# A change to a kernel

A Trainium2 kernel in Tile. Each change is traced through the code before it is run; then its result is given, and at the end why.

## The inputs

From the reference program:

~~~python
D_MODEL = 2048
BATCH = 1
SEQ = 512
DEPTH = 1
CHUNK = 64
D_MIX = D_MODEL
D_CONV = D_MIX // 2
CONV_GROUPS = 8
CONV_WIDTH = 3
D_GLA_V = D_MIX - D_CONV
GLA_HEADS = 4
GLA_DV = D_GLA_V // GLA_HEADS
GLA_DK = GLA_DV // 2
D_GLA_K = GLA_HEADS * GLA_DK
GATE_RANK = 16
GATE_NORMALIZER = 16.0
D_FF = 4 * D_MODEL
EPS = 1e-6
IN_SIZES = (D_CONV, D_CONV, D_CONV, D_GLA_K, D_GLA_K, D_GLA_V, D_GLA_V, GATE_RANK)
D_IN = sum(IN_SIZES)
kernel_name = "hymba_conv_gla_sqrelu_block"
_drawn_inputs = setup_inputs
def setup_inputs(seed: int = 0) -> dict:
    key = jax.random.key(seed)
    ks = jax.random.split(key, 14)
    f32 = jnp.float32
    nrm = lambda k, shape, s: jax.random.normal(k, shape, f32) * s
    gain = lambda k, shape: 1.0 + 0.02 * jax.random.normal(k, shape, f32)
    return {
        "x": jax.random.normal(ks[0], (BATCH, SEQ, D_MODEL), f32),
        "norm1_g": gain(ks[1], (DEPTH, D_MODEL)),
        "w_in": nrm(ks[2], (DEPTH, D_MODEL, D_IN), D_MODEL ** -0.5),
        "w_gate_up": nrm(ks[3], (DEPTH, GATE_RANK, D_GLA_K), GATE_RANK ** -0.5),
        "b_gate": nrm(ks[4], (DEPTH, D_GLA_K), 0.1),
        "conv_w": nrm(ks[5], (DEPTH, D_CONV, CONV_WIDTH), CONV_WIDTH ** -0.5),
        "conv_norm_g": gain(ks[6], (DEPTH, D_CONV)),
        "gla_norm_g": gain(ks[7], (DEPTH, GLA_DV)),
        "w_out": nrm(ks[8], (DEPTH, D_MIX, D_MODEL), D_MIX ** -0.5),
        "norm2_g": gain(ks[9], (DEPTH, D_MODEL)),
        "w_ff1": nrm(ks[10], (DEPTH, D_MODEL, D_FF), D_MODEL ** -0.5),
        "w_ff2": nrm(ks[11], (DEPTH, D_FF, D_MODEL), D_FF ** -0.5),
        "norm_f_g": gain(ks[12], (D_MODEL,)),
    }
def setup_inputs(seed=0):
    import zlib
    import numpy as np
    out = dict(_drawn_inputs(seed))
    spreads = {}
    factors = {'b_gate': 3.608,
     'conv_norm_g': 4.672,
     'gla_norm_g': 7.89,
     'norm2_g': 3.511,
     'norm_f_g': 2.913}
    for name, (base, spread) in spreads.items():
        noise = np.random.default_rng([zlib.crc32(name.encode()), seed]).standard_normal(out[name].shape)
        drawn = base * np.exp(spread * noise) if base else spread * noise
        out[name] = __import__('jax').numpy.asarray(drawn.astype(out[name].dtype))
    for name, factor in factors.items():
        out[name] = (out[name] * factor).astype(out[name].dtype)
    return out
~~~

## The kernel

This version passes the check below. Parts that the changes do not touch are left out, as marked.

~~~python
from contextlib import ExitStack
import concourse.bass as bass
import concourse.tile as tile
from concourse import mybir
from concourse.masks import make_identity
from concourse._compat import with_exitstack
F32 = mybir.dt.float32
F32R = mybir.dt.float32r
AF = mybir.ActivationFunctionType
ALU = mybir.AluOpType
PSUM = bass.MemoryType.PSUM
P = 128
SEQ = 512
D = 2048
NT = SEQ // P
KT = D // P
D_CONV = 1024
NG = 8
HEADS = 4
DK = 128
DV = 256
CHUNK = 64
NCHUNK = SEQ // CHUNK
RANK = 16
D_FF = 4 * D
EPS = 1e-6
UNIT = 1056
HALF = SEQ // 2
NPAIR = D_FF // (2 * P)
FORMS = (1, 5, 7, 3, 6, 2, 4)
RAWS = 4
ORDERS = ((1, 3, 2, 5, 7, 6, 4), (1, 6, 5, 3, 7, 2, 4))
NCB = 6
# ... lines 34 to 38 left out
):
    nc = tc.nc
    V, S, T, G = nc.vector, nc.scalar, nc.tensor, nc.gpsimd
    const = ctx.enter_context(tc.tile_pool(name="const", bufs=1))
    act = ctx.enter_context(tc.tile_pool(name="act", bufs=1))
    wp = ctx.enter_context(tc.tile_pool(name="wp", bufs=2))
    front = ctx.enter_context(ExitStack())
    ps = front.enter_context(tc.tile_pool(name="ps", bufs=1, space=PSUM))
    def bank(name, tag="mm"):
        return ps.tile([P, 512], F32, name=name, tag=tag, bufs={"mm": 4, "aux": 2, "one": 2}[tag])
    def const_tile(name, shape, dt=F32):
        return const.tile(shape, dt, name=name, tag=name)
    def unit(src, n, name, pieces=1, before=None):
        raw = wp.tile([P, UNIT], F32, name=f"raw_{name}", tag="raw", bufs=RAWS)
        hi = wp.tile([P, UNIT], F32R, name=f"hi_{name}", tag="hi", bufs=3)
        lo = wp.tile([P, UNIT], F32R, name=f"lo_{name}", tag="lo", bufs=3)
        m = n // pieces
        for p in range(pieces):
            c = slice(p * m, (p + 1) * m)
            if before:
                before(p)
            nc.sync.dma_start(raw[:, c], src[:, c])
            S.copy(hi[:, c], raw[:, c])
            V.tensor_tensor(out=lo[:, c], in0=raw[:, c], in1=hi[:, c].bitcast(F32), op=ALU.subtract)
        return hi, lo
    def mm3(dst, l, r, start, stop):
        T.matmul(dst, l[0], r[0], start=start, stop=False)
        T.matmul(dst, l[0], r[1], start=False, stop=False)
        T.matmul(dst, l[1], r[0], start=False, stop=stop)
    def slot(name, i, shape):
        return act.tile(shape, F32R, name=name, tag=f"s{i}")
    pair_tiles = {}
    def parts(name, kt):
        if kt % 2 == 0 or (name, kt // 2) not in pair_tiles:
            pair_tiles[name, kt // 2] = [
                slot(f"{name}{p}_{kt // 2}", kt // 2 + 8 * n, [P, 2, SEQ]) for n, p in enumerate("hl")
            ]
        return [t[:, kt % 2, :] for t in pair_tiles[name, kt // 2]]
    def split_scaled(src, g, name, kt):
        hi, lo = parts(name, kt)
        S.activation(hi, src, AF.Copy, scale=g)
        V.scalar_tensor_tensor(out=lo, in0=src, scalar=g, in1=hi.bitcast(F32), op0=ALU.mult, op1=ALU.subtract)
        return hi, lo
    def split(src, name, kt, into=None):
        hi, lo = into or parts(name, kt)
        S.copy(hi, src)
        V.tensor_tensor(out=lo, in0=src, in1=hi.bitcast(F32), op=ALU.subtract)
        return hi, lo
    def rsqrt_of(dst, a, pool, name):
        t = pool.tile(list(a.shape), F32, name=f"t_{name}", tag=f"rs_t{a.shape[1]}", bufs=1)
# ... lines 89 to 97 left out
        V.scalar_tensor_tensor(out=t, in0=dst, scalar=-0.5, in1=dst, op0=ALU.mult, op1=ALU.mult)
        V.tensor_tensor(out=t, in0=t, in1=a, op=ALU.mult)
        V.scalar_tensor_tensor(out=dst, in0=t, scalar=1.5, in1=dst, op0=ALU.add, op1=ALU.mult)
    def sum_parts(dst, w, hl):
        T.matmul(dst, w, hl[0], start=True, stop=False)
        T.matmul(dst, w, hl[1], start=False, stop=True)
    def mean_eps(a, ss, n):
        V.tensor_scalar(out=a, in0=ss, scalar1=1.0 / n, scalar2=EPS, op0=ALU.mult, op1=ALU.add)
# ... lines 106 to 109 left out
    S.activation(warm, warm, AF.Copy, scale=warm)
    ident = const_tile("ident", [P, P])
    make_identity(nc, ident)
    g2t = const_tile("g2t", [P, KT])
# ... lines 114 to 120 left out
    r1 = const_tile("r1", [P, NT])
    r1b = const_tile("r1b", [P, SEQ])
# ... lines 123 to 138 left out
    V.memset(block[CHUNK:, 1:2], 1.0 / 16.0)
    def feature_major(wsrc, src, name, hook=None):
        b = bank(f"fm_{name}")
        for kt in range(KT):
            if kt % 8 == 0:
                h, l = unit(wsrc[:, kt * P : (kt + 8) * P], 1024, f"{name}_{kt}")
            c = slice(kt % 8 * P, (kt % 8 + 1) * P)
            mm3(b, (h[:, c], l[:, c]), src[kt], kt == 0, kt == KT - 1)
            if hook:
                hook(kt)
        return b
    def token_major(src, wsrc, w0, nunit, ncol, ktu, name, put, hook=None, before=None, ready=()):
        bs = [bank(f"tm_{name}{i}") for i in range(NT)]
        last = nunit * ktu - 1
        for j in range(nunit):
            if j < len(ready):
                h, l = ready[j]
            else:
                h, l = unit(wsrc[w0 + j], ktu * ncol, f"{name}_{j}", *((2, before) if before and j == 0 else ()))
            for i in range(NT):
                t = slice(i * P, (i + 1) * P)
                for m in range(ktu):
                    kt = j * ktu + m
                    c = slice(m * ncol, (m + 1) * ncol)
                    mm3(bs[i][:, :ncol], (src[kt][0][:, t], src[kt][1][:, t]), (h[:, c], l[:, c]), kt == 0, kt == last)
            if hook:
                hook(j)
        for i in range(NT):
            put(i, bs[i])
    sums = []
    def load_quarters(src, i0, n, name):
        raws = []
        for q in range(4):
            raw = wp.tile([P, UNIT], F32, name=f"raw_{name}{q}", tag="raw", bufs=RAWS)
            nc.sync.dma_start(raw[:, :n], src[i0 + q])
            raws.append(raw[:, :n])
        return raws
    def split_w(src, n, name):
        hi = wp.tile([P, UNIT], F32R, name=f"hi_{name}", tag="hi", bufs=3)
        lo = wp.tile([P, UNIT], F32R, name=f"lo_{name}", tag="lo", bufs=3)
        S.copy(hi[:, :n], src)
        V.tensor_tensor(out=lo[:, :n], in0=src, in1=hi[:, :n].bitcast(F32), op=ALU.subtract)
        return hi, lo
    def plus(in0, in1, n, name, into=None):
        w = into
        if w is None:
            w = sums[-1].tile([P, 1024], F32, name=f"w_{name}", tag="w", bufs=2)[:, :n]
        V.tensor_tensor(out=w, in0=in0, in1=in1, op=ALU.add)
        return w
    def block_forms(src, i0, n, name):
        b12, b11, b21, b22 = load_quarters(src, i0, n, name)
        w = {}
        def parts_of(f):
            if f in (5, 6) and 1 not in w:
                w[1] = plus(b11, b12, n, f"{name}5")
                w["early"] = f == 6
            if f == 6:
                w[3] = plus(w[1], b21, n, f"{name}6", None if w["early"] else w[1])
            if f == 4:
                w[4] = plus(w[3], b22, n, f"{name}4", w[3])
            if f == 7:
                w[7] = plus(b11, b21, n, f"{name}7")
            v = {1: b12, 3: b21, 2: b22, 5: w.get(1), 6: w.get(3), 4: w.get(4), 7: w.get(7)}[f]
            return split_w(v, n, f"{name}{f}")
        return parts_of
    keep = front.enter_context(ExitStack())
    kp = keep.enter_context(tc.tile_pool(name="kp", bufs=1))
    kk = kp.tile([P, NT, 512], F32, name="kk", tag="kk")
    alow = kp.tile([P, NT, RANK], F32, name="alow", tag="alow")
    ss1 = kp.tile([P, NT, 2], F32, name="ss1", tag="ss1")
    a1 = kp.tile([P, NT], F32, name="a1", tag="a1")
    r1sq = kp.tile([P, NT], F32, name="r1sq", tag="r1sq")
    def along_free(dst, col, factor, name, pool):
        b = bank(f"{name}_ps", "one")
        d = None
        for i in range(NT + 1):
            if i:
                T.matmul(b[:, (i - 1) * P : i * P], onesg, d, start=True, stop=True)
            if i < NT:
                d = pool.tile([P, P], F32, name=f"{name}_d{i}", tag="diag", bufs=1)
                V.tensor_scalar_mul(d, ident, col[:, i : i + 1])
                yield
        S.activation(dst, b, AF.Copy, scale=factor)
# ... lines 222 to 226 left out
    w_ready = []
    yt = [None] * KT
    banks_taken = [0]
    def next_bank(name):
        tag = ("mm", "mm", "mm", "mm", "aux", "aux", "one", "one")[banks_taken[0] % 8]
        banks_taken[0] += 1
        return bank(name, tag)
    with tc.tile_pool(name="mb", bufs=1) as mb:
# ... lines 235 to 237 left out
        def x_pair(p):
            tag = ("b4", "b4", "w")[p % 3]
            xp[p] = mb.tile([P, 2, SEQ], F32, name=f"xt_{p}", tag=tag, bufs={"b4": 4, "w": 2}[tag])
            return xp[p]
        def load_u(p):
            part = x_pair(p)
            nc.sync.dma_start(part, x_t[:, 2 * p : 2 * p + 2, :])
            for m in range(2):
                S.activation(part[:, m, :], part[:, m, :], AF.Copy, scale=g1t[:, 2 * p + m : 2 * p + m + 1])
                u.append(parts("u", 2 * p + m))
            hi, lo = pair_tiles["u", p]
            S.copy(hi, part)
            V.tensor_tensor(out=lo, in0=part, in1=hi.bitcast(F32), op=ALU.subtract)
        def load_first(kt):
            part = (xp[kt // 2] if kt % 2 else x_pair(kt // 2))[:, kt % 2, :]
            nc.sync.dma_start(part, x_t[:, kt, :])
            S.activation(part, part, AF.Copy, scale=g1t[:, kt : kt + 1])
            u.append(split(part, "u", kt))
        def u_forms(p):
            b = xp[p].rearrange("p a (b c) -> p (a b) c", b=2)
            t75, t63 = (
                mb.tile([P, 2, HALF], F32, name=f"uf{n}_{p}", tag=("q", "t", "x", "v")[p % 2 * 2 + n]) for n in range(2)
# ... lines 260 to 265 left out
            hi, lo = (mb.tile([P, 4, HALF], F32R, name=f"U{q}{p}", tag=f"U{q}{p}") for q in "hl")
# ... lines 267 to 303 left out
        def norm1():
            for i in range(NT):
                for c in range(2):
                    xi = mb.tile([P, D // 2], F32, name=f"x_{i}{c}", tag="b4", bufs=4)
                    nc.gpsimd.dma_start(xi, x[i * P : (i + 1) * P, c * (D // 2) : (c + 1) * (D // 2)])
                    S.activation(xi, xi, AF.Square, accum_out=ss1[:, i, c : c + 1])
                    yield
            V.tensor_reduce(out=a1, in_=ss1, op=ALU.add, axis=mybir.AxisListType.X)
            mean_eps(a1, a1, D)
            rsqrt_of(r1, a1, mb, "r1")
            V.tensor_tensor(out=r1sq, in0=r1, in1=r1, op=ALU.mult)
            yield from along_free(r1b, r1, float(P), "r1b", mb)
        steps1 = norm1()
        def project_v(n):
            dst = {f: next_bank(f"v_{n}{f}") for f in ORDERS[1]}
            had = {}
            def value(f, name, in1, kind):
                t = mb.tile([P, 2, HALF], F32, name=f"{name}_{n}", tag=name)
                V.tensor_tensor(out=t, in0=dst[f].rearrange("p (a b) -> p a b", a=2), in1=in1, op=kind)
                had[name] = t
            def block(f, q, in1, kind):
                t = mb.tile([P, 2, HALF], F32, name=f"c{q}_{n}", tag="b4", bufs=4)
                V.tensor_tensor(out=t, in0=dst[f].rearrange("p (a b) -> p a b", a=2), in1=in1, op=kind)
                nc.gpsimd.dma_start(v_keep[2 * n + q % 2][:, q // 2 * 2 : q // 2 * 2 + 2, :], t)
            for grp in range(2):
                forms = block_forms(w_v, 4 * (2 * n + grp), 1024, f"v{n}{grp}")
                for f in ORDERS[grp]:
# ... lines 331 to 345 left out
                    if f == 1:
                        had["q"] = mb.tile([P, 2, HALF], F32, name=f"q_{n}", tag="q")
# ... lines 348 to 363 left out
        for _ in steps1:
            pass
        def feature_pair(g, name):
            forms = block_forms(w_pairs, 4 * g, 1024, name)
            def product(f, dst, start):
                hi, lo = forms(f)
                for p in range(KT // 2):
                    c = slice(p * P, (p + 1) * P)
                    sh, sl = uforms[p][f]
                    for m, (l, r) in enumerate(((hi, sh), (hi, sl), (lo, sh))):
                        T.matmul(
                            dst[:, :HALF], l[:, c], r, start=start and p == m == 0,
                            stop=p == KT // 2 - 1 and m == 2, skip_group_check=True,
                        )
            def half(tag):
                return mb.tile([P, HALF], F32, name=f"{tag}_{name}", tag=tag)
            ba, bc, bd, bb, be = (next_bank(f"{k}_{name}") for k in "acdbe")
            y = mb.tile([P, 2, SEQ], F32, name=f"y_{name}", tag="b4", bufs=4)
# ... lines 382 to 412 left out
    with tc.tile_pool(name="mix", bufs=1, reuse_waits="tile") as mix:
        def wide(name, tag, bufs=1):
            return mix.tile([P, NT, 512], F32, name=name, tag=tag, bufs=bufs)
        r1sb = mix.tile([P, SEQ], F32, name="r1sb", tag="r1sb")
        eab = mix.tile([P, SEQ], F32, name="eab", tag="eab")
        graw = mix.tile([96, 512], F32, name="graw", tag="cv")
        g3 = mix.tile([96, 512], F32R, name="g3", tag="ca")
        kd = [kk, wide("kk_odd", "kk2")]
        al3 = mix.tile([P, NT, 96], F32R, name="al3", tag="al3")
        alt = mix.tile([96, SEQ], F32R, name="alt", tag="up")
        dec_ps = bank("dec", "one")
        dec = mix.tile([P, HEADS * NCHUNK], F32, name="dec_s", tag="dec_s")
        def gate_alt():
            b = bank("altr", "aux")
            for i in range(NT):
                T.transpose(b[:96, i * P : (i + 1) * P], al3[:, i, :].bitcast(F32), ident)
            S.copy(alt, b[:96, :])
        mag = wide("mag", "og0")
        ls = wide("ls", "og1")
        def gate_in(i):
            b = bank(f"lg_{i}", "aux")
            T.matmul(b, alt[:, i * P : (i + 1) * P], g3, start=True, stop=True)
            S.activation(mag[:, i, :], b, AF.Abs)
            V.tensor_scalar_min(ls[:, i, :], b, 0.0)
        def gate_log():
            S.activation(mag, mag, AF.Exp, scale=-1.0)
            S.activation(mag, mag, AF.Ln, bias=1.0)
            V.tensor_tensor(out=ls, in0=ls, in1=mag, op=ALU.subtract)
        def gate_decay(i):
            hl = [mix.tile([P, 512], F32R, name=f"ls{p}_{i}", tag=f"{'hc'[i % 2]}{p}") for p in "hl"]
# ... lines 443 to 445 left out
            t = mix.tile([P, 512], F32, name=f"ge_{i}", tag="ha")
# ... lines 447 to 462 left out
        def load_head(h):
            vv = mix.tile([P, NT, DV], F32, name=f"vv_{h}", tag="vv", bufs=3)
            nc.gpsimd.dma_start(vv, v_keep[h])
            qt = mix.tile([P, SEQ], F32, name=f"q_{h}", tag="q", bufs=3)
            nc.gpsimd.dma_start(qt, q_keep[h // 2][:, h % 2, :])
            vq[h] = vv, qt
# ... lines 469 to 507 left out
        def gla(h):
# ... lines 509 to 513 left out
            for c in range(NCHUNK):
# ... lines 515 to 520 left out
                st = mix.tile([P, DV], F32, name=f"st_{c}{h}", tag="st", bufs=4)
# ... lines 522 to 536 left out
            sq = [mix.tile([P, SEQ], F32, name=f"osq_{h}{d}", tag=f"hs{d}") for d in range(2)]
# ... lines 538 to 540 left out
            hl = [mix.tile([P, SEQ], F32R, name=f"os{p}_{h}", tag=f"h{p}") for p in "hl"]
# ... lines 542 to 545 left out
            a = mix.tile([P, SEQ], F32, name=f"oa_{h}", tag="ha")
            V.scalar_tensor_tensor(out=a, in0=m, scalar=0.5 / DK, in1=eab, op0=ALU.mult, op1=ALU.add)
            rs = mix.tile([P, SEQ], F32, name=f"ors_{h}", tag="hs1")
            rsqrt_of(rs, a, mix, f"o{h}")
            for d in range(2):
                k = 2 * h + d
                g = og[k // 4][:, k % 4, :]
                t = mix.tile([P, SEQ], F32, name=f"oy_{k}", tag="hs0")
# ... lines 554 to 559 left out
        def conv(j, hook, hook_last):
            if j % 4 == 0:
                yraw.append(wide(f"y_{j}", "yr", bufs=2))
            if j < NCB:
                cb = mix.tile([P, SEQ], F32, name=f"cb_{j}", tag="cb", bufs=2)
# ... lines 565 to 567 left out
            cc = mix.tile([P, SEQ], F32, name=f"cc_{j}", tag="cc")
            V.tensor_tensor(out=cc, in0=b, in1=r1sb, op=ALU.mult)
            b = feature_major(w_feat[n + 1], u, f"ch{j}", hook)
            up = mix.tile([P, SEQ + 2], F32, name=f"up_{j}", tag="up")
            V.memset(up[:, 0:2], 0.0)
            V.tensor_tensor(out=up[:, 2:], in0=b, in1=cc, op=ALU.mult)
            cv = mix.tile([P, SEQ], F32, name=f"cv_{j}", tag="cv")
# ... lines 575 to 583 left out
            sq = mix.tile([P, SEQ], F32, name=f"csq_{j}", tag="cc")
            S.activation(sq, cv, AF.Square)
            hl = [mix.tile([P, SEQ], F32R, name=f"cs{p}_{j}", tag=f"c{p}") for p in "hl"]
            split(sq, None, None, hl)
            def norm():
                m = bank(f"cm_{j}", "one")
                sum_parts(m, onesr, hl)
                a = mix.tile([P, SEQ], F32, name=f"ca_{j}", tag="ca")
                V.tensor_tensor(out=a, in0=m, in1=eab, op=ALU.add)
                rs = mix.tile([P, SEQ], F32, name=f"crs_{j}", tag="up")
                rsqrt_of(rs, a, mix, f"c{j}")
                V.scalar_tensor_tensor(
                    out=yraw[j // 4][:, j % 4, :], in0=cv, scalar=cgt[:, j : j + 1], in1=rs,
                    op0=ALU.mult, op1=ALU.mult,
                )
            return norm
        def y_conv(j):
            yt[8 + j] = split(yraw[j // 4][:, j % 4, :], "y", 8 + j)
        def y_last(kt):
            if kt < 8:
                yt[kt] = split(og[kt // 4][:, kt % 4, :], "y", kt)
            elif kt < 15:
                y_conv(kt - 8)
            if kt in (5, 9):
                w_ready.append(unit(w_out[len(w_ready)], 1024, f"ready{kt}"))
        def all_steps():
            yield from gates()
            for h in range(HEADS):
                yield from gla(h)
                yield from (None,) * 6
        steps = all_steps()
        norm = None
        for j in range(NG):
            calls = [0]
            def hook(kt):
                if calls[0] == 18 and norm:
                    norm()
                calls[0] += 1
                next(steps, None)
# ... lines 623 to 633 left out
    sums.append(ctx.enter_context(tc.tile_pool(name="wt", bufs=1, reuse_waits="tile")))
    hf = ctx.enter_context(tc.tile_pool(name="hf", bufs=1))
    late = ExitStack()
    res = late.enter_context(tc.tile_pool(name="res", bufs=1))
    chunks = [slice(0, 512), slice(512, 1024), slice(1024, 1536), slice(1536, 1792), slice(1792, 2048)]
    xs = [
        [res.tile([P, c.stop - c.start], F32, name=f"xr_{n}{i}", tag=f"x{n}{i}") for i in range(NT)]
        for n, c in enumerate(chunks)
    ]
    for n, c in enumerate(chunks):
        for i in range(NT):
            nc.gpsimd.dma_start(xs[n][i], x[i * P : (i + 1) * P, c])
    ss2 = const_tile("ss2", [P, NT, 5])
    r2 = const_tile("r2", [P, NT])
    wide_forms = {}
    hforms = [{} for _ in range(KT // 2)]
    PLACES = {7: 0, 5: 1, 3: 2, 1: 3, 6: 5, 2: 6, 4: 7}
    def h_pair(p, pool):
        h = pool.tile([P, 8, HALF], F32, name=f"h_{p}", tag="h", bufs=1)
        for e, k0 in ((0, 3), (1, 6)):
            kt = 2 * p + e
            n, k = divmod(kt, 4) if kt < 12 else divmod(kt - 6, 2)
            b = bank(f"htr_{kt}", "aux")
            for i in range(NT):
                T.transpose(b[:, i * P : (i + 1) * P], xs[n][i][:, k * P : (k + 1) * P], ident)
            V.scalar_tensor_tensor(
                out=h[:, k0 : k0 + 2, :].rearrange("p a b -> p (a b)"), in0=b, scalar=g2t[:, kt : kt + 1],
                in1=r1b, op0=ALU.mult, op1=ALU.mult,
            )
        V.tensor_tensor(
            out=h[:, 0:2, :], in0=h[:, 4:5, :].to_broadcast([P, 2, HALF]), in1=h[:, 3:8:4, :], op=ALU.subtract
        )
        V.tensor_tensor(out=h[:, 5, :], in0=h[:, 3, :], in1=h[:, 1, :], op=ALU.subtract)
        V.tensor_tensor(out=h[:, 2, :], in0=h[:, 6, :], in1=h[:, 5, :], op=ALU.subtract)
        if p < 4:
            if p == 0:
                for n, f in enumerate(FORMS):
                    wide_forms[f] = [
                        hf.tile([P, 4, HALF], F32R, name=f"S{q}{f}", tag=f"h{2 * n + m}") for m, q in enumerate("hl")
                    ]
            for f in (1, 2, 4, 5, 7, 6, 3):
                hi, lo = hforms[p][f] = [t[:, p, :] for t in wide_forms[f]]
                S.copy(hi, h[:, PLACES[f], :])
                V.tensor_tensor(out=lo, in0=h[:, PLACES[f], :], in1=hi.bitcast(F32), op=ALU.subtract)
            return
        for e, (a, b) in enumerate(((0, 4), (5, 8))):
            hi, lo = (
                act.tile([P, 4, HALF], F32R, name=f"S{q}{p}{e}", tag=f"s{2 * (p - 4) + e + 8 * m}")
                for m, q in enumerate("hl")
            )
            S.copy(hi[:, : b - a, :], h[:, a:b, :])
            V.tensor_tensor(
                out=lo[:, : b - a, :], in0=h[:, a:b, :], in1=hi[:, : b - a, :].bitcast(F32), op=ALU.subtract
            )
            for f, k in PLACES.items():
                if a <= k < b:
                    hforms[p][f] = [hi[:, k - a, :], lo[:, k - a, :]]
    with tc.tile_pool(name="n2", bufs=1) as n2:
        def out_chunk(n, wsrc, w0, nunit, ncol, ktu, hook, ready=()):
            def put(i, b):
                xc = xs[n][i]
                V.tensor_tensor(out=xc, in0=b[:, :ncol], in1=xc, op=ALU.add)
                sq = bank(f"sq2_{n}{i}", "one")
                S.activation(sq[:, :ncol], xc, AF.Square, accum_out=ss2[:, i, n : n + 1])
                for c in range(chunks[n].start, chunks[n].stop, HALF):
                    keep_x = c_keep[c % 1024 // HALF][i // 2 * 2 + c // 1024]
                    nc.gpsimd.dma_start(keep_x[:, i % 2, :], xc[:, c - chunks[n].start :][:, :HALF])
            token_major(yt, wsrc, w0, nunit, ncol, ktu, f"op{n}", put, hook, None, ready)
        def pairs_at(at):
            return lambda j: [h_pair(p, n2) for p in at.get(j, ())]
        for n in range(3):
            at = {2: (2 * n - 2,), 5: (2 * n - 1,)} if n else {}
            out_chunk(n, w_out, 8 * n, 8, 512, 2, pairs_at(at), w_ready if n == 0 else ())
        for n in (3, 4):
            at = {0: (4,), 1: (5,), 2: (6,)} if n == 4 else {}
            out_chunk(n, w_out_tail, 4 * (n - 3), 4, HALF, 4, pairs_at(at))
        first_forms = block_forms(w_ff1, 0, 1024, "f1_0")
        ready = {f: first_forms(f) for f in (1, 5, 7)}
        h_pair(7, n2)
        a2 = n2.tile([P, NT], F32, name="a2", tag="a2")
        V.tensor_reduce(out=a2, in_=ss2, op=ALU.add, axis=mybir.AxisListType.X)
        mean_eps(a2, a2, D)
        rsqrt_of(r2, a2, n2, "r2")
        V.reciprocal(a2, r1)
        V.tensor_tensor(out=r2, in0=r2, in1=a2, op=ALU.mult)
        V.tensor_tensor(out=r2, in0=r2, in1=r2, op=ALU.mult)
    late.close()
    front.close()
    fb = ctx.enter_context(tc.tile_pool(name="fb", bufs=1, space=PSUM, reuse_waits="tile"))
    def fbank(name):
        return fb.tile([P, 512], F32, name=name, tag="fb", bufs=8)
    stage = ctx.enter_context(tc.tile_pool(name="stage", bufs=1, reuse_waits="tile"))
    PLACE = {1: 0, 2: 1, 4: 2, 7: 3, 5: 4, 6: 5, 3: 6}
    first = [(hf, f"h{n}") for n in range(14)]
    second = [(act, f"s{k + 8 * m}") for e in range(2) for k in range(e, 8, 2) for m in range(2)]
    def in_slot(slot, name, dt=F32R):
        return slot[0].tile([P, 4, HALF], dt, name=name, tag=slot[1])
    aforms = {}
    raw_forms = {}
    def form_load(blk, grp, k):
        f = ORDERS[grp][k]
        if grp == 0 and PLACE[f] > 2:
            aforms[blk, 0, f] = [in_slot(first[2 * k + e], f"a{'hl'[e]}{blk}0{f}") for e in range(2)]
            for dst, src in zip(aforms[blk, 0, f], a_parts[2 * blk]):
                nc.gpsimd.dma_start(dst, src[PLACE[f] - 3])
            return
        m = 2 if (blk, grp) == (3, 1) else 4
        name = f"st_{blk}{grp}{f}"
        raw = stage.tile([P, 4, HALF], F32, name=name, tag="st", bufs=4)
        nc.gpsimd.dma_start(raw[:, :m, :], a_keep[2 * blk + grp][PLACE[f]][:, :m, :])
        raw_forms[blk, grp, k] = raw
    def form_split(blk, grp, k):
        f = ORDERS[grp][k]
        raw = raw_forms[blk, grp, k]
# ... lines 748 to 755 left out
        V.tensor_tensor(out=lo[:, :m, :], in0=raw[:, :m, :], in1=hi[:, :m, :].bitcast(F32), op=ALU.subtract)
        aforms[blk, grp, f] = hi, lo
    AGENDA_FIRST = (
# ... lines 759 to 761 left out
    AGENDA = (
# ... lines 763 to 766 left out
    for blk in range(4):
        whole = ((2, 0, 1), (5, 0, 3), (8, 0, 4), (10, 0, 5)) if blk else ((8, 0, 1), (10, 0, 3), (11, 0, 4), (12, 0, 5))
        todo = [(p, 0, form_load, g, k) for p, g, k in whole]
        for g, k, p0, p1 in AGENDA if blk else AGENDA_FIRST:
            todo += [(p0, 2, form_load, g, k), (p1, 1, form_split, g, k)]
        for p, _, what, g, k in sorted(todo, key=lambda t: t[:2]):
            agenda.setdefault((8 * blk - 2 + p // 7, p % 7), []).append((what, blk, g, k))
    def on_agenda(*key):
        for what, *args in agenda.get(key, ()):
            what(*args)
    with tc.tile_pool(name="f1", bufs=1, reuse_waits="tile") as f1:
        for g in range(NPAIR):
            forms = block_forms(w_ff1, 4 * g, 1024, f"f1_{g}") if g else first_forms
            def product(f, dst, start, pairs=range(8)):
                if g or f not in ready:
                    ready[f] = forms(f)
                hi, lo = ready[f]
                if 7 in pairs:
                    del ready[f]
                for p in pairs:
                    c = slice(p * P, (p + 1) * P)
                    sh, sl = hforms[p][f]
                    for m, (l, r) in enumerate(((hi, sh), (hi, sl), (lo, sh))):
                        T.matmul(
                            dst[:, :HALF], l[:, c], r, start=start and p == m == 0,
                            stop=p == 7 and m == 2, skip_group_check=True,
                        )
                on_agenda(g - NPAIR, FORMS.index(f))
            def half(name, bufs=2):
                return f1.tile([P, HALF], F32, name=f"{name}_{g}", tag=name, bufs=bufs)
            ba, bc, bd, bb, be = (fbank(f"f1{k}_{g}") for k in "acdbe")
            y = f1.tile([P, 8, HALF], F32, name=f"y_{g}", tag="y", bufs=2)
            if g == 0:
                for f, b in ((1, ba), (5, bc), (7, bd)):
                    product(f, b, True, range(7))
                product(5, bc, False, (7,))
                product(1, ba, False, (7,))
            else:
                product(1, ba, True)
            q1 = half("q1")
            S.copy(q1, ba[:, :HALF])
            if g:
                product(5, bc, True)
            q5 = half("q5")
            S.copy(q5, bc[:, :HALF])
            if g:
                product(7, bd, True)
            else:
                product(7, bd, False, (7,))
            product(3, bc, False)
            product(6, bb, True)
            u_ = half("u")
            V.tensor_tensor(out=u_, in0=bb[:, :HALF], in1=q1, op=ALU.subtract)
            v_ = half("v")
            V.tensor_tensor(out=v_, in0=bd[:, :HALF], in1=u_, op=ALU.add)
            V.tensor_tensor(out=y[:, 1, :], in0=bc[:, :HALF], in1=u_, op=ALU.add)
            V.tensor_tensor(out=y[:, 0, :], in0=q5, in1=v_, op=ALU.add)
            product(2, ba, False)
            product(4, be, True)
            S.activation(y[:, 2, :], ba[:, :HALF], AF.Relu)
            V.tensor_tensor(out=y[:, 3, :], in0=be[:, :HALF], in1=v_, op=ALU.subtract)
# ... lines 828 to 843 left out
            hi = stage.tile([P, 4, HALF], F32R, name=f"yh_{g}", tag="st", bufs=4)
# ... lines 845 to 850 left out
    with tc.tile_pool(name="ff", bufs=1, reuse_waits="tile") as ff:
        def product2(blk, grp, f, m, dst, hi, lo):
            ah, al = aforms[blk, grp, f]
            for k in range(m):
                c = slice(k * HALF, (k + 1) * HALF)
                for i in range(2):
                    t = slice(i * P, (i + 1) * P)
                    d = dst[:, i * HALF : (i + 1) * HALF]
                    for e, (l, r) in enumerate(((ah, hi), (ah, lo), (al, hi))):
                        T.matmul(
                            d, l[:, k, t], r[:, c], start=grp == k == i == e == 0,
                            stop=grp == 1 and k == m - 1 and e == 2, skip_group_check=True,
                        )
        def evict(blk, n, f, dst, had):
            p = dst[f].rearrange("p (a b) -> p a b", a=2)
            def value(name, in0, in1, kind, bufs):
                t = ff.tile([P, 2, HALF], F32, name=f"{name}_{blk}{n}", tag=name[0], bufs=bufs)
                V.tensor_tensor(out=t, in0=in0, in1=in1, op=kind)
                return t
            def block(q, in0, in1, kind):
                t = value(f"c{q}", in0, in1, kind, 4)
                for i in range(2):
                    k = q // 2 * 2 + i
                    S.activation(t[:, i, :], t[:, i, :], AF.Copy, scale=r2[:, k : k + 1])
                nc.gpsimd.dma_start(c_keep[n][q], t, accum_op=ALU.add)
            if f == 1:
                had["q"] = ff.tile([P, 2, HALF], F32, name=f"q_{blk}{n}", tag="q", bufs=1)
# ... lines 878 to 892 left out
        def load_x(n):
            for i in range(NT):
                for c in range(2):
                    nc.gpsimd.dma_start(x3t[i][c][:, n, :], c_keep[n][i // 2 * 2 + c][:, i % 2, :])
# ... lines 897 to 921 left out
        def next_slot(name):
            taken[0] += 1
            return in_slot(slots[taken[0] - 1], name)
        def pair_split(src, name):
            hi, lo = next_slot(f"{name}h"), next_slot(f"{name}l")
            S.copy(hi, src)
            V.tensor_tensor(out=lo, in0=src, in1=hi.bitcast(F32), op=ALU.subtract)
            return hi, lo
        w2 = {}
        def last_weights(n):
            for j in range(2):
                raw = wp.tile([P, UNIT], F32, name=f"raw_e{n}{j}", tag="raw", bufs=RAWS)
                nc.sync.dma_start(raw[:, :1024], w_ff2_last[2 * n + j])
                hi, lo = pair_split(raw[:, :1024].rearrange("p (a b) -> p a b", a=4), f"w{n}{j}")
                for e in range(2):
                    w2[n, 2 * j + e] = [t[:, 2 * e : 2 * e + 2, :].rearrange("p a b -> p (a b)") for t in (hi, lo)]
# ... lines 938 to 941 left out
        for g in range(2):
            raw = stage.tile([P, 4, HALF], F32, name=f"st_e{g}", tag="st", bufs=4)
# ... lines 944 to 949 left out
        gft = [stage.tile([P, 4, HALF], F32, name=f"gft{c}", tag="st", bufs=4) for c in range(2)]
# ... lines 951 to 954 left out
        ss3 = ff.tile([P, NT, 4], F32, name="ss3", tag="ss3")
        def flat(t, n):
            return t[n // 2][:, 2 * (n % 2) : 2 * (n % 2) + 2, :].rearrange("p a b -> p (a b)")
        for i in range(NT):
# ... lines 959 to 961 left out
            for n in order:
# ... lines 963 to 969 left out
                sq = ff.tile([P, 2, HALF], F32, name=f"sq3_{n}{i}", tag="c", bufs=4)
# ... lines 971 to 973 left out
            a3 = ff.tile([P, 1], F32, name=f"a3_{i}", tag="a3", bufs=2)
            r3 = ff.tile([P, 1], F32, name=f"r3_{i}", tag="r3", bufs=2)
# ... lines 976 to 987 left out
def laid_out(inputs):
    import numpy as np
    get = lambda n: np.ascontiguousarray(inputs[n])
    def units(w, ktu, ncol):
        k, n = w.shape
        w = w.reshape(k // (P * ktu), ktu, P, n // ncol, ncol).transpose(3, 0, 2, 1, 4)
        return np.ascontiguousarray(w).reshape(-1, P, ktu * ncol)
# ... lines 995 to 1002 left out
    def quarters(w, m):
        w = w.reshape(m, 2, P, 2, 4, HALF).transpose(4, 1, 3, 2, 0, 5).reshape(4, 4, P, m * HALF)
        return w[:, [1, 0, 2, 3]]
# ... lines 1006 to 1008 left out
    def feature_pairs(w):
        n = w.shape[1] // (2 * P)
        w = w.reshape(8, 2, P, n, 2, P).transpose(3, 1, 4, 2, 0, 5).reshape(n, 4, P, 8 * P)
        return np.ascontiguousarray(w[:, [1, 0, 2, 3]]).reshape(4 * n, P, 8 * P)
# ... lines 1013 to 1034 left out
def build(nc, shapes):
    args = [nc.dram_tensor(f"in_{n}", s, F32, kind="ExternalInput").ap() for n, s in shapes.items()]
    args.append(nc.dram_tensor("out_0", (SEQ, D), F32, kind="ExternalOutput").ap())
    with tile.TileContext(nc) as tc:
        hymba_kernel(tc, *args)
def kernel(**inputs):
    import numpy as np
    import concourse.bacc as bacc
    from concourse.bass_utils import run_bass_kernel_spmd
    arrays = {n: np.ascontiguousarray(a) for n, a in laid_out(inputs).items()}
    nc = bacc.Bacc("TRN2", target_bir_lowering=False, num_devices=1, dynamic_dma_scratch_size=8192)
    build(nc, {n: a.shape for n, a in arrays.items()})
    r = run_bass_kernel_spmd(nc, [{f"in_{n}": a for n, a in arrays.items()}], core_ids=[0])
    return r.results[0]["out_0"][None]
~~~

## The check

Each version is built for the chip and then run in the instruction-level simulator with its race detector on. The run must end, and the outputs must be finite and agree with the reference within bounds. A version can fail by a data race, a semaphore race, a deadlock, NaN or inf, wrong values, a read of memory that it has not written, or a refusal by the build. The simulator fills memory that was never written with NaN and refuses most reads of bytes that still belong to an earlier tile. Tile gives a tile its slot at its first write; tiles of one tag take their slots in the order in which the code first writes them, while other ready work may be reordered; a deadlock over slots is found when the kernel is built.

## Change 1, to the kernel above

~~~diff
--- before.py
+++ after.py
@@ -1,4 +1,4 @@
-from contextlib import ExitStack
+from contextlib import ExitStack, nullcontext
 import concourse.bass as bass
 import concourse.tile as tile
 from concourse import mybir
@@ -48,6 +48,7 @@
         return ps.tile([P, 512], F32, name=name, tag=tag, bufs={"mm": 4, "aux": 2, "one": 2}[tag])
     def const_tile(name, shape, dt=F32):
         return const.tile(shape, dt, name=name, tag=name)
+    last_cast = [None]
     def unit(src, n, name, pieces=1, before=None):
         raw = wp.tile([P, UNIT], F32, name=f"raw_{name}", tag="raw", bufs=RAWS)
         hi = wp.tile([P, UNIT], F32R, name=f"hi_{name}", tag="hi", bufs=3)
@@ -58,7 +59,7 @@
             if before:
                 before(p)
             nc.sync.dma_start(raw[:, c], src[:, c])
-            S.copy(hi[:, c], raw[:, c])
+            last_cast[0] = S.copy(hi[:, c], raw[:, c])
             V.tensor_tensor(out=lo[:, c], in0=raw[:, c], in1=hi[:, c].bitcast(F32), op=ALU.subtract)
         return hi, lo
     def mm3(dst, l, r, start, stop):
@@ -147,7 +148,7 @@
             if hook:
                 hook(kt)
         return b
-    def token_major(src, wsrc, w0, nunit, ncol, ktu, name, put, hook=None, before=None, ready=()):
+    def token_major(src, wsrc, w0, nunit, ncol, ktu, name, put, hook=None, before=None, ready=(), ahead=None):
         bs = [bank(f"tm_{name}{i}") for i in range(NT)]
         last = nunit * ktu - 1
         for j in range(nunit):
@@ -163,6 +164,8 @@
                     mm3(bs[i][:, :ncol], (src[kt][0][:, t], src[kt][1][:, t]), (h[:, c], l[:, c]), kt == 0, kt == last)
             if hook:
                 hook(j)
+        if ahead:
+            ahead()
         for i in range(NT):
             put(i, bs[i])
     sums = []
@@ -173,9 +176,12 @@
             nc.sync.dma_start(raw[:, :n], src[i0 + q])
             raws.append(raw[:, :n])
         return raws
-    def split_w(src, n, name):
-        hi = wp.tile([P, UNIT], F32R, name=f"hi_{name}", tag="hi", bufs=3)
-        lo = wp.tile([P, UNIT], F32R, name=f"lo_{name}", tag="lo", bufs=3)
+    def split_w(src, n, name, own=None):
+        if own is None:
+            hi = wp.tile([P, UNIT], F32R, name=f"hi_{name}", tag="hi", bufs=3)
+            lo = wp.tile([P, UNIT], F32R, name=f"lo_{name}", tag="lo", bufs=3)
+        else:
+            hi, lo = (own.tile([P, n], F32R, name=f"{e}_{name}", tag=f"own{e}") for e in ("hi", "lo"))
         S.copy(hi[:, :n], src)
         V.tensor_tensor(out=lo[:, :n], in0=src, in1=hi[:, :n].bitcast(F32), op=ALU.subtract)
         return hi, lo
@@ -188,7 +194,7 @@
     def block_forms(src, i0, n, name):
         b12, b11, b21, b22 = load_quarters(src, i0, n, name)
         w = {}
-        def parts_of(f):
+        def parts_of(f, own=None):
             if f in (5, 6) and 1 not in w:
                 w[1] = plus(b11, b12, n, f"{name}5")
                 w["early"] = f == 6
@@ -199,7 +205,7 @@
             if f == 7:
                 w[7] = plus(b11, b21, n, f"{name}7")
             v = {1: b12, 3: b21, 2: b22, 5: w.get(1), 6: w.get(3), 4: w.get(4), 7: w.get(7)}[f]
-            return split_w(v, n, f"{name}{f}")
+            return split_w(v, n, f"{name}{f}", own)
         return parts_of
     keep = front.enter_context(ExitStack())
     kp = keep.enter_context(tc.tile_pool(name="kp", bufs=1))
@@ -637,34 +643,53 @@
     res = late.enter_context(tc.tile_pool(name="res", bufs=1))
     chunks = [slice(0, 512), slice(512, 1024), slice(1024, 1536), slice(1536, 1792), slice(1792, 2048)]
     xs = [
-        [res.tile([P, c.stop - c.start], F32, name=f"xr_{n}{i}", tag=f"x{n}{i}") for i in range(NT)]
-        for n, c in enumerate(chunks)
+        [None] * NT for _ in chunks
     ]
-    for n, c in enumerate(chunks):
+    def load_xs(n):
         for i in range(NT):
-            nc.gpsimd.dma_start(xs[n][i], x[i * P : (i + 1) * P, c])
+            if n < 4:
+                xs[n][i] = res.tile([P, 512], F32, name=f"xr_{n}{i}", tag=f"x{n % 2}{i}")
+            else:
+                xs[n][i] = xs[3][i][:, HALF:]
+            if n < 3:
+                nc.gpsimd.dma_start(xs[n][i], x[i * P : (i + 1) * P, chunks[n]])
+            elif n == 3:
+                nc.gpsimd.dma_start(xs[n][i], x[i * P : (i + 1) * P, 1536:2048])
+    for n in range(2):
+        load_xs(n)
     ss2 = const_tile("ss2", [P, NT, 5])
     r2 = const_tile("r2", [P, NT])
     wide_forms = {}
     hforms = [{} for _ in range(KT // 2)]
     PLACES = {7: 0, 5: 1, 3: 2, 1: 3, 6: 5, 2: 6, 4: 7}
-    def h_pair(p, pool):
-        h = pool.tile([P, 8, HALF], F32, name=f"h_{p}", tag="h", bufs=1)
+    h_tiles = {}
+    def h_load(p, pool):
+        h = h_tiles[p] = pool.tile([P, 8, HALF], F32, name=f"h_{p}", tag="h", bufs=2)
         for e, k0 in ((0, 3), (1, 6)):
             kt = 2 * p + e
             n, k = divmod(kt, 4) if kt < 12 else divmod(kt - 6, 2)
             b = bank(f"htr_{kt}", "aux")
             for i in range(NT):
                 T.transpose(b[:, i * P : (i + 1) * P], xs[n][i][:, k * P : (k + 1) * P], ident)
-            V.scalar_tensor_tensor(
-                out=h[:, k0 : k0 + 2, :].rearrange("p a b -> p (a b)"), in0=b, scalar=g2t[:, kt : kt + 1],
-                in1=r1b, op0=ALU.mult, op1=ALU.mult,
-            )
+            to = h[:, k0 : k0 + 2, :].rearrange("p a b -> p (a b)")
+            if p < 7:
+                S.activation(to, b, AF.Copy, scale=g2t[:, kt : kt + 1])
+            else:
+                V.scalar_tensor_tensor(
+                    out=to, in0=b, scalar=g2t[:, kt : kt + 1], in1=r1b, op0=ALU.mult, op1=ALU.mult
+                )
+    def h_sums(p, pool):
+        h_load(p, pool)
+        h = h_tiles[p]
         V.tensor_tensor(
             out=h[:, 0:2, :], in0=h[:, 4:5, :].to_broadcast([P, 2, HALF]), in1=h[:, 3:8:4, :], op=ALU.subtract
         )
         V.tensor_tensor(out=h[:, 5, :], in0=h[:, 3, :], in1=h[:, 1, :], op=ALU.subtract)
         V.tensor_tensor(out=h[:, 2, :], in0=h[:, 6, :], in1=h[:, 5, :], op=ALU.subtract)
+    def h_pair(p, pool):
+        if p not in h_tiles:
+            h_sums(p, pool)
+        h = h_tiles[p]
         if p < 4:
             if p == 0:
                 for n, f in enumerate(FORMS):
@@ -682,33 +707,69 @@
                 for m, q in enumerate("hl")
             )
             S.copy(hi[:, : b - a, :], h[:, a:b, :])
-            V.tensor_tensor(
+            last_split[0] = V.tensor_tensor(
                 out=lo[:, : b - a, :], in0=h[:, a:b, :], in1=hi[:, : b - a, :].bitcast(F32), op=ALU.subtract
             )
             for f, k in PLACES.items():
                 if a <= k < b:
                     hforms[p][f] = [hi[:, k - a, :], lo[:, k - a, :]]
+    last_added, last_split = [None], [None]
     with tc.tile_pool(name="n2", bufs=1) as n2:
-        def out_chunk(n, wsrc, w0, nunit, ncol, ktu, hook, ready=()):
+        ready = {}
+        def first_weights():
+            forms = block_forms(w_ff1, 0, 1024, "f1_0")
+            for f in (1, 5, 7):
+                ready[f] = forms(f, res if f == 7 else None)
+            ready["forms"] = forms
+        def out_chunk(n, wsrc, w0, nunit, ncol, ktu, hook, ready=(), ahead=None):
             def put(i, b):
-                xc = xs[n][i]
-                V.tensor_tensor(out=xc, in0=b[:, :ncol], in1=xc, op=ALU.add)
+                xc = xs[n][i][:, :ncol]
+                last_added[0] = V.tensor_tensor(out=xc, in0=b[:, :ncol], in1=xc, op=ALU.add)
                 sq = bank(f"sq2_{n}{i}", "one")
                 S.activation(sq[:, :ncol], xc, AF.Square, accum_out=ss2[:, i, n : n + 1])
                 for c in range(chunks[n].start, chunks[n].stop, HALF):
                     keep_x = c_keep[c % 1024 // HALF][i // 2 * 2 + c // 1024]
                     nc.gpsimd.dma_start(keep_x[:, i % 2, :], xc[:, c - chunks[n].start :][:, :HALF])
-            token_major(yt, wsrc, w0, nunit, ncol, ktu, f"op{n}", put, hook, None, ready)
-        def pairs_at(at):
-            return lambda j: [h_pair(p, n2) for p in at.get(j, ())]
+            token_major(yt, wsrc, w0, nunit, ncol, ktu, f"op{n}", put, hook, None, ready, ahead)
+        def steps_of(n, at):
+            def hook(j):
+                if j == 1 and n:
+                    with tc.issue_after(last_cast[0].ins):
+                        for i in range(NT):
+                            xc = xs[n - 1][i][:, : chunks[n - 1].stop - chunks[n - 1].start]
+                            S.activation(xc, xc, AF.Copy, scale=r1[:, i : i + 1])
+                for what, p in at.get(j, ()):
+                    what(p, n2)
+            return hook
         for n in range(3):
-            at = {2: (2 * n - 2,), 5: (2 * n - 1,)} if n else {}
-            out_chunk(n, w_out, 8 * n, 8, 512, 2, pairs_at(at), w_ready if n == 0 else ())
+            at = {2: ((h_pair, 2 * n - 2),), 5: ((h_pair, 2 * n - 1),)} if n else {}
+            if n:
+                load_xs(n + 1)
+            out_chunk(n, w_out, 8 * n, 8, 512, 2, steps_of(n, at), w_ready if n == 0 else ())
         for n in (3, 4):
-            at = {0: (4,), 1: (5,), 2: (6,)} if n == 4 else {}
-            out_chunk(n, w_out_tail, 4 * (n - 3), 4, HALF, 4, pairs_at(at))
-        first_forms = block_forms(w_ff1, 0, 1024, "f1_0")
-        ready = {f: first_forms(f) for f in (1, 5, 7)}
+            if n == 4:
+                load_xs(4)
+                at = {0: ((h_pair, 4),), 1: ((h_pair, 5),), 2: ((h_pair, 6),)}
+            else:
+                at = {2: ((h_sums, 4),), 3: ((h_sums, 5),)}
+            out_chunk(n, w_out_tail, 4 * (n - 3), 4, HALF, 4, steps_of(n, at), (), first_weights if n == 4 else None)
+        def multiply(f, dst, start, pairs=range(8)):
+            hi, lo = ready[f]
+            if 7 in pairs:
+                del ready[f]
+            for p in pairs:
+                c = slice(p * P, (p + 1) * P)
+                sh, sl = hforms[p][f]
+                for m, (l, r) in enumerate(((hi, sh), (hi, sl), (lo, sh))):
+                    T.matmul(
+                        dst[:, :HALF], l[:, c], r, start=start and p == m == 0,
+                        stop=p == 7 and m == 2, skip_group_check=True,
+                    )
+        first_banks = {f: bank(f"f1{k}_0") for f, k in ((1, "a"), (5, "c"), (7, "d"))}
+        multiply(1, first_banks[1], True, range(7))
+        h_load(7, n2)
+        multiply(5, first_banks[5], True, range(7))
+        multiply(7, first_banks[7], True, range(7))
         h_pair(7, n2)
         a2 = n2.tile([P, NT], F32, name="a2", tag="a2")
         V.tensor_reduce(out=a2, in_=ss2, op=ALU.add, axis=mybir.AxisListType.X)
@@ -718,8 +779,6 @@
         V.tensor_tensor(out=r2, in0=r2, in1=a2, op=ALU.mult)
         V.tensor_tensor(out=r2, in0=r2, in1=r2, op=ALU.mult)
     late.close()
-    front.close()
-    fb = ctx.enter_context(tc.tile_pool(name="fb", bufs=1, space=PSUM, reuse_waits="tile"))
     def fbank(name):
         return fb.tile([P, 512], F32, name=name, tag="fb", bufs=8)
     stage = ctx.enter_context(tc.tile_pool(name="stage", bufs=1, reuse_waits="tile"))
@@ -776,43 +835,32 @@
             what(*args)
     with tc.tile_pool(name="f1", bufs=1, reuse_waits="tile") as f1:
         for g in range(NPAIR):
-            forms = block_forms(w_ff1, 4 * g, 1024, f"f1_{g}") if g else first_forms
+            if g == 1:
+                front.close()
+                fb = ctx.enter_context(tc.tile_pool(name="fb", bufs=1, space=PSUM, reuse_waits="tile"))
+            forms = block_forms(w_ff1, 4 * g, 1024, f"f1_{g}") if g else ready["forms"]
             def product(f, dst, start, pairs=range(8)):
-                if g or f not in ready:
-                    ready[f] = forms(f)
-                hi, lo = ready[f]
+                if f not in ready:
+                    with tc.issue_after(last_split[0].ins) if g == 1 else nullcontext():
+                        ready[f] = forms(f)
+                multiply(f, dst, start, pairs)
                 if 7 in pairs:
-                    del ready[f]
-                for p in pairs:
-                    c = slice(p * P, (p + 1) * P)
-                    sh, sl = hforms[p][f]
-                    for m, (l, r) in enumerate(((hi, sh), (hi, sl), (lo, sh))):
-                        T.matmul(
-                            dst[:, :HALF], l[:, c], r, start=start and p == m == 0,
-                            stop=p == 7 and m == 2, skip_group_check=True,
-                        )
-                on_agenda(g - NPAIR, FORMS.index(f))
+                    on_agenda(g - NPAIR, FORMS.index(f))
             def half(name, bufs=2):
                 return f1.tile([P, HALF], F32, name=f"{name}_{g}", tag=name, bufs=bufs)
-            ba, bc, bd, bb, be = (fbank(f"f1{k}_{g}") for k in "acdbe")
+            if g == 0:
+                ba, bc, bd = (first_banks[f] for f in (1, 5, 7))
+                bb, be = (bank(f"f1{k}_0", "one") for k in "be")
+            else:
+                ba, bc, bd, bb, be = (fbank(f"f1{k}_{g}") for k in "acdbe")
             y = f1.tile([P, 8, HALF], F32, name=f"y_{g}", tag="y", bufs=2)
-            if g == 0:
-                for f, b in ((1, ba), (5, bc), (7, bd)):
-                    product(f, b, True, range(7))
-                product(5, bc, False, (7,))
-                product(1, ba, False, (7,))
-            else:
-                product(1, ba, True)
+            product(1, ba, g > 0, range(8) if g else (7,))
             q1 = half("q1")
             S.copy(q1, ba[:, :HALF])
-            if g:
-                product(5, bc, True)
+            product(5, bc, g > 0, range(8) if g else (7,))
             q5 = half("q5")
             S.copy(q5, bc[:, :HALF])
-            if g:
-                product(7, bd, True)
-            else:
-                product(7, bd, False, (7,))
+            product(7, bd, g > 0, range(8) if g else (7,))
             product(3, bc, False)
             product(6, bb, True)
             u_ = half("u")
~~~

### Trace

1. The hunks in the diff's order.
 - The import gains `nullcontext`. `unit` stores its last ScalarE cast in `last_cast[0]`.
 - `token_major` gains `ahead`, called after its matmuls and before its `put` calls.
 - `split_w` and `parts_of` gain `own`, a pool for private `[P, 1024]` hi/lo tiles (tags `ownhi`, `ownlo`).
 - `xs` becomes lazily loaded: tags `x{n % 2}{i}`, 8 slots of 2 KiB; `xs[4]` is a view of the upper half of `xs[3]`.
 - `h_pair` is cut into `h_load` (transposes and evacuation), `h_sums` (load plus differences) and `h_pair` (splits), with a dictionary `h_tiles`; tag `h` goes from 1 to 2 buffers. For `p < 7` the evacuation is a ScalarE Copy without `r1b`.
 - `steps_of` scales `xs[n - 1]` by `r1`. `first_weights` prepares forms 1, 5 and 7; `multiply` runs them for pairs 0..6 into three "mm" banks.
 - `front.close()` and the `fb` pool move to `g == 1`; group 0 takes its five banks from `ps`.

2. `load_xs` and its slots. At n = 1 the loop calls `load_xs(2)` before `out_chunk(1, ...)`, so the DMA into tag `x0i` is traced before the hook of chunk 1 reads `xs[0]`. Does that close a cycle? The DMA waits for the release of `xs[0]`, whose last accessors are the scaling at j = 1 and the transposes of pairs 0 and 1. These need `put` of chunk 0, the casts of chunk 1 and "aux" banks, none of which needs `xs[2]`. Other ready work may go ahead, so the DMA merely waits. At n = 2, `load_xs(3)` does the same against `xs[1]` and pairs 2 and 3. At n = 4, `load_xs(4)` only slices `xs[3][i][:, HALF:]`, whose bytes the 512-column DMA wrote.

3. Scaling by `r1`. Before, each h was transpose × g2 × `r1b`. Now `S.activation(xc, xc, AF.Copy, scale=r1[:, i : i + 1])` multiplies rows (tokens) before the transpose, and `h_load` multiplies by `g2t`. Which chunks have been scaled when they are transposed?
 - Pairs 0, 1 read chunk 0 in n = 1 at j = 2 and 5, after j = 1.
 - Pairs 2, 3 read chunk 1 in n = 2, likewise.
 - Pairs 4, 5 (kt 8..11, chunk 2) are loaded in n = 3 at j = 2 and 3.
 - Pair 6 (kt 12, 13; `divmod(6, 2)` = (3, 0), and (3, 1)) is loaded in n = 4 at j = 2, after j = 1 scaled `xs[3][:, :256]`.
 - Pair 7 reads chunk 4, never scaled, and takes the `r1b` branch.

 Every pair has exactly one factor. The `c_keep` DMAs are traced before the in-place scaling, so the write waits for those reads and DRAM keeps unscaled values.

4. `issue_after(last_cast[0].ins)`: at j = 1 with n ≥ 1 there is no `ready` list, so `unit` for j = 1 has just set `last_cast[0]`. The edge points backwards in the trace, from ScalarE work to an earlier ScalarE cast. No forward edge arises.

5. The split of `h_pair`, run by hand. The new lines are:
 `if p not in h_tiles:` / `h_sums(p, pool)`, and in `h_load`: `h = h_tiles[p] = pool.tile(...)`.
 - p = 0 (n = 1, j = 2): 0 is not a key, so `h_sums` runs `h_load`, then the three differences. Places 3, 4, 6, 7 come from `h_load`; 0, 1, 5 and 2 from the differences. All eight are written.
 - p = 4: `(h_sums, 4)` at n = 3, j = 2 writes all eight places; at n = 4, `h_pair(4)` finds the key and goes straight to the splits. Correct.
 - p = 6: `h_pair(6)` finds no key and runs `h_sums`. Correct.
 - p = 7: the code writes `h_load(7, n2)` between `multiply(1, ...)` and `multiply(5, ...)`. That call sets `h_tiles[7]` and writes places 3, 4 (k0 = 3) and 6, 7 (k0 = 6). Then `h_pair(7, n2)` is called.

6. For p = 7, does anything else write places 0, 1, 2 and 5? The three `V.tensor_tensor` differences stand only in `h_sums`. `h_sums` is called from `h_pair` under `p not in h_tiles`, and from `at` for pairs 4 and 5. At `h_pair(7, n2)` the key 7 is present, so the guard is false. Hence for `h_7` the differences never run, and places 0, 1, 2 and 5 have no writer.

7. Who reads them? `h_pair(7)` skips the `p < 4` branch and runs `for e, (a, b) in enumerate(((0, 4), (5, 8)))`. Trip 0: `S.copy(hi[:, :4, :], h[:, 0:4, :])` reads places 0..2, which lack a writer, and place 3. Trip 1: `S.copy(hi[:, :3, :], h[:, 5:8, :])` reads place 5, also without one. The VectorE subtractions read the same slices. By `PLACES`, these are forms 7, 5, 3 and 6 of pair 7, consumed by group 0's pair-7 matmuls and by every later group.

8. What do those bytes hold? Tag `h` has two buffers and pairs are first written in the order 0, 1, ..., 7, so `h_7` takes a slot that an earlier pair, such as 5, has used. Places 0, 1, 2 and 5 there still carry the earlier tile's data. The stated simulator rule refuses such a read; had the bytes been untouched they would be NaN. No schedule avoids this, because no instruction ever writes them for `h_7`.

9. `own=res` for form 7. `late.close()` closes `res` while `product(7, bd, g > 0, (7,))` in group 0 still reads `ready[7]`. Is that another failure? `ownhi` lies in `res` after the 16 KiB of `xs`, where the later `stage` and `f1` pools may be placed. A tile's release depends on all its accessors, and those last matmuls need only `bd` and `hforms[7][7]`, not `q1` or `y`. So a wait there closes no cycle. How the builder treats a tile of a closed pool is not settled by the printed lines; it is a possible fault only.

10. Banks of group 0. Three "mm" banks follow the four of chunk 4, freed by the `put` adds; `bb` and `be` take the two "one" banks after `sq2`. `multiply` starts at p = m = 0 with `start=True` over pairs 0..6, and the later call passes `False` with pair 7, stopping at m = 2. The Trainium skill's PSUM page says a matmul without the first flag accumulates where the bit is set, so each sum continues in its own bank. `product(3, bc, False)` accumulates onto form 5's bank after `q5` is copied, as intended. `fb` exists only from `g == 1`, and group 0 never calls `fbank`.

11. `product` at g = 1 wraps `forms(f)` in `issue_after(last_split[0].ins)`. `last_split[0]` was set in `h_pair(7)`, an earlier VectorE instruction, and the name is bound before any hook calls `h_pair`. This closes.

12. Weighing. The certain fault is that `h_load(7, n2)` registers the key which makes `h_pair(7, n2)` skip the differences, so the ScalarE split reads four of eight places that `h_7` never wrote. It holds on every schedule and ranks above the uncertain use of `ownhi` after `late.close()`. The forecast is that the run stops at the read of places 0..2 of `h_7`, bytes left from an earlier pair.

Verdict before the run: it reads memory that it has not written, or goes out of bounds (chance of passing: 3 in 100).

### Result

The version read memory that it had not written, or went out of bounds.

~~~text
RuntimeError: Attempt to read data for sbuf tensor h_7_7257 (id: 908) accessed memory that's potentially conflicting with
  - h_5_6897 (line 667, id: 870)
~~~

## Trying a fix

Steps 5 to 8 found this fault: the message's `h_7_7257` is pair 7's tile, and `h_5_6897` (line 667) left the unwritten places. A repair must write places 0, 1, 2 and 5 after the load; `h_sums(7, n2)` supplies both without changing the guard.

~~~diff
--- before.py
+++ after.py
@@ -768,5 +768,5 @@
         first_banks = {f: bank(f"f1{k}_0") for f, k in ((1, "a"), (5, "c"), (7, "d"))}
         multiply(1, first_banks[1], True, range(7))
-        h_load(7, n2)
+        h_sums(7, n2)
         multiply(5, first_banks[5], True, range(7))
         multiply(7, first_banks[7], True, range(7))
~~~

`h_sums(7, n2)` loads pair 7 where `h_load` stood and adds the three differences, so all eight places are written before `h_pair(7, n2)` splits them; no tile or bank is added. The differences now precede `multiply(5, ...)` in the trace, but wait only for the load. The remaining risk is step 9's: form 7's tiles in `res` are read after `late.close()`. The build accepted that, which weighs towards a pass without settling it. Chance of passing: 77 in 100.

The patched version passed the check.

The pass confirms that the patch cures the fault: with `h_sums(7, n2)` all eight places of `h_7` are written before the split. It gives up little of the change: pair 7's differences are now traced before `multiply(5, ...)`, and `h_load` keeps no caller but `h_sums`. The guard in `h_pair`, which still tests for the load alone, was the other place to mend. The patched version was not run on a chip.

## Why change 1 failed

The deciding rule, that most reads of bytes that still belong to an earlier tile are refused, comes from the stated check. Before the change `h_pair` loaded the tile and formed the differences in one unguarded body, so each call wrote all eight places. A chip would be harmed: by the code, pair 5's stale differences would enter forms 7, 5, 3 and 6 of pair 7, giving wrong sums (not run).

The trace in hindsight. The forecast was right, and for the right cause. Steps 5 to 8 decided it and hold; step 8's guess at pair 5 matches the message. Step 9 left the use of form 7's `res` tiles after `late.close()` open; the patch does not touch it, so the patched version keeps it, and the pass settles that doubt for the check only. The deciding steps rested on no left-out lines; step 10's remark that group 0 never calls `fbank` could not be checked in the left-out lines 828 to 843 and 845 to 850, and step 9's placement of later pools over `ownhi` was a guess.

To carry over. When a helper is split into stages and a dictionary entry made by the first stage also serves as the "already done" test for the later ones, trace every index that calls the first stage alone and list which slices of its tile still lack a writer.
